# A change to a kernel

A Trainium2 kernel in raw Bass. Each change is traced through the code before it is run; then its result is given, and at the end why.

## The inputs

From the reference program:

~~~python
D_MODEL = 1024
BATCH = 1
SEQ = 256
DEPTH = 2
HEAD_DIM = 64
MIX_WIDTH = D_MODEL
N_HEADS_A = (MIX_WIDTH // 2) // (2 * HEAD_DIM)
DV_A = 2 * HEAD_DIM
N_HEADS_B = (MIX_WIDTH // 2) // HEAD_DIM
DILATED_PATTERNS = ((128, 1), (512, 4), (2048, 16))
N_HEADS_C = (MIX_WIDTH // 2) // HEAD_DIM
MOBA_BLOCK = 256
MOBA_TOPK = 3
MOBA_Q_CHUNK = 16
N_HEADS_D = (MIX_WIDTH // 2) // HEAD_DIM
FORGET_BIAS_INIT = 4.0
Q_BLOCK = 128
NUM_BUCKETS = 32
MAX_DISTANCE = 128
N_BIAS_HEADS = max(N_HEADS_A + N_HEADS_B, N_HEADS_C)
D_FF = -(-8 * D_MODEL // (3 * 256)) * 256
LN_EPS = 1e-5
DEEPNORM_ALPHA = (2 * DEPTH) ** 0.25
DEEPNORM_BETA = (8 * DEPTH) ** -0.25
ATTN_SCALE = HEAD_DIM ** -0.5
AB_SIZES = [N_HEADS_A * 2 * HEAD_DIM, N_HEADS_A * 2 * HEAD_DIM, N_HEADS_A * DV_A,
            N_HEADS_B * HEAD_DIM, N_HEADS_B * HEAD_DIM, N_HEADS_B * HEAD_DIM]
CD_SIZES = [N_HEADS_C * HEAD_DIM] * 3 + [N_HEADS_D * HEAD_DIM] * 3 + [N_HEADS_D]
IN_AB = sum(AB_SIZES)
def setup_inputs(seed=0):
    out = dict(first_inputs(seed))
    for name, value in second_inputs(seed + 1).items():
        if name != "x":
            out[name + "_2"] = value
    return out
def setup_inputs(seed=0):
    import zlib
    import numpy as np
    out = dict(_drawn_inputs(seed))
    spreads = {}
    factors = {'b_ada': 2.987,
     'diff_subln_g': 8.0,
     'forget_b': 24.696,
     'ssd_conv_b_2': 3.359,
     's5_a_re_2': 64.0,
     's5_b_re_2': 2.892,
     's5_b_im_2': 2.887,
     's5_c_re_2': 2.883,
     's5_c_im_2': 2.886,
     's5_b_glu_2': 8.0,
     'attn_q_norm_2': 8.0,
     'attn_k_norm_2': 8.0,
     'attn_rel_bias_2': 8.0,
     'pool_scale_2': 3.12}
    for name, (base, spread) in spreads.items():
        noise = np.random.default_rng([zlib.crc32(name.encode()), seed]).standard_normal(out[name].shape)
        drawn = base * np.exp(spread * noise) if base else spread * noise
        out[name] = jnp.asarray(drawn.astype(out[name].dtype))
    for name, factor in factors.items():
        out[name] = (out[name] * factor).astype(out[name].dtype)
    return out
~~~

## The kernel

This version passes the check below. Parts that the changes do not touch are left out, as marked.

~~~python
from contextlib import ExitStack
import numpy as np
import concourse.bass as bass
from concourse import mybir
F32 = mybir.dt.float32
F32R = mybir.dt.float32r
BF16 = mybir.dt.bfloat16
ACT = mybir.ActivationFunctionType
ALU = mybir.AluOpType
AX = mybir.AxisListType
P = 128
T = 256
TT = T // P
D = 1024
KC = D // P
# ... lines 16 to 30 left out
_PHASES = [("ab", 12), ("o_ab", 4), ("ff0", 33), ("cd", 12), ("o_cd", 4), ("ff1", 33), ("f1a", 33), ("even", 8),
# ... lines 32 to 37 left out
PROJ = {"ab": 0, "cd": 12, "even": 24, "odd": 32}
TR = {n: i for i, n in enumerate(["ab", "o_ab", "ff0", "cd", "o_cd", "ff1", "f1a", "even", "o_even", "f2a", "f1b",
                                  "odd", "o_odd", "f2b"])}
SUMS = {n: i for i, n in enumerate(["o_ab", "ff0", "o_cd", "ff1", "f1a", "o_even", "f2a", "f1b", "o_odd", "f2b"])}
FFN = {n: i for i, n in enumerate(["ff0", "ff1", "f1a", "f2a", "f1b", "f2b"])}
# ... lines 43 to 68 left out
def build_program(nc, a, out):
    ctx = ExitStack()
    with ctx:
# ... lines 72 to 75 left out
        bank = [ctx.enter_context(nc.psum_tensor(f"bank{i}", [P, 512], F32)) for i in range(8)]
# ... lines 77 to 81 left out
        hH = sb("hH", [P, KC, T], F32R)
        hL = sb("hL", [P, KC, T], F32R)
# ... lines 84 to 129 left out
        pW = {"ab": (gate1[:, 1, 0:512], gate1[:, 1, 512:768]), "cd": (carve(late, 4096, 512), carve(late, 4608, 256)),
# ... lines 131 to 139 left out
        ada_out = [sem(f"ada_out{i}") for i in range(2)]
# ... lines 141 to 153 left out
        def ev(name):
            if name not in events:
                events[name] = sem("e_" + name)
            return events[name]
# ... lines 158 to 172 left out
        for l, s in ((0, "a"), (1, "b")):
            for f in ("1", "2"):
                ffn_w[f"f{f}{s}"] = (a[f"ffn{f}_w_gate_2"][l], 0, a[f"ffn{f}_w_up_2"][l], 0, a[f"ffn{f}_w_down_2"][l])
        o_w = {"o_ab": a["w_o"][0], "o_cd": a["w_o"][1], "o_even": a["even_w_out_2"][0], "o_odd": a["odd_w_out_2"][0]}
        EVEN_COLS = [512 + 256 * i for i in range(4)] + [1544, 1800, 0, 256]
        ODD_COLS = [1536, 1792, 0, 512, 256, 768, 1024, 1280]
        toep = nc.dram_tensor("toep_scratch", [28, TOEP], F32, kind="Internal")
        def blocks(z):
            return z.rearrange("p (b t) -> p b t", t=P)
        def backwards(z):
            return blocks(z)[:, :, ::-1]
        def toep_tile(row, heads):
            return bass.AP(toep, row * TOEP, [[1, P], [TOEP, heads], [1, T]])
        HEADS = {
            "ab": [(h, 64 * m, 128 * h, 128, h, 128 * h) for h in range(4) for m in range(2)]
            + [(4 + b // 2, 64 * (b % 2), 512 + 64 * b, 64, 4 + b, 512 + 64 * b) for b in range(8)],
            "cd": [(h // 2, 64 * (h % 2), 64 * h, 64, h, 64 * h) for h in range(8)]
            + [(4 + h // 2, 64 * (h % 2), 512 + 64 * h, 64, None, 512 + 64 * h) for h in range(8)],
            "odd": [(h // 2, 64 * (h % 2), 64 * h, 64, h, 64 * h) for h in range(8)],
        }
        PAIR0 = {"ab": 0, "cd": 8, "odd": 16}
        def copies(name, p):
# ... lines 195 to 205 stand in the diff
        BUSY = {"ff0": (8, 9), "cd": (5, 5), "ff1": (8, 9), "f1a": (4, 9), "even": (0, 6)}
        BUSY_BANK = {n: 4 if n in ("ff0", "ff1") else 0 for n in TR}
        ADA_STEPS = ({2: [(1, 2, 0, 4)], 3: [(1, 2, 4, 8)], 4: [(0, 2, 0, 4)], 5: [(0, 2, 4, 8)],
                      6: [(1, 3, 0, 5)], 7: [(1, 3, 5, 8)], 8: [(0, 3, 0, 3)], 9: [(0, 3, 3, 6)], 10: [(0, 3, 6, 8)],
                      11: [(1, 4, 0, 4)], 12: [(1, 4, 4, 8)], 14: [(1, 5, 0, 3)], 15: [(1, 5, 3, 6)], 16: [(1, 5, 6, 8)]},
                     {s + 4 * i: [(0, 6 + i, *((0, 3), (3, 6), (6, 8))[s - 2])] for s in (2, 3, 4) for i in range(2)})
        ADA_TURN = ({4: (1, 2), 6: (0, 2), 8: (1, 3), 11: (0, 3), 13: (1, 4)}, {5: (0, 6), 9: (0, 7)})
        ADA_DONE = ({5: (1, 2), 7: (0, 2), 9: (1, 3), 12: (0, 3), 13: (1, 4)}, {6: (0, 6), 10: (0, 7)})
        ADA_LAST = (1, 5)
        BEFORE_RMS = ("f1a", "f2a", "f1b", "f2b")
        RMS = {n: i for i, n in enumerate(["f1a", "even", "f2a", "f1b", "odd", "f2b"])}
        RFFN = {n: i for i, n in enumerate(["f1a", "f2a", "f1b", "f2b"])}
        ones_col = ones[:, 0:1]
        mx = carve(small, 0, 3, 2)
        sums = carve(small, 8, 4, 2)
        rs = carve(small, 16, 4, 2)
        stat = carve(small, 24, 2, 16)
        mv = carve(small, 56, 2, 2)
        std = carve(small, 60, 2)
        rstd = carve(small, 62, 2)
        lam = carve(small, 64, 8)
        hstat = carve(small, 72, 2, 16)
# ... lines 228 to 294 left out
        for name in TR:
            TRD[name] = n_groups
            n_groups += {"o_ab": 2, "o_cd": 0, "o_even": 0, "o_odd": 0}.get(name, 4)
        T32 = {"ab": 0, "cd": 2, "even": 4, "o_even": 6, "f2a": 10, "f1b": 14, "f2b": 18}
        T32_ODD = {"ab": 0, "ff0": 2, "cd": 6, "ff1": 8, "f1a": 12, "even": 16}
        NORMED = {"ff0": 0, "ff1": 1, "f1a": 2}
        LN_TR = {0: "ff0", 1: "cd", 2: "ff1", 3: "f1a"}
        XPART = {n: i for i, n in enumerate(["even", "f2a", "f1b", "odd", "f2b"])}
# ... lines 303 to 313 left out
        def even_pe(pe, mm, cols_unit, part, rows_half, rows_last, narrow, row_bc, keep_busy, turn_tile):
# ... lines 315 to 326 left out
            def lags():
                for n in range(16):
                    m, q = n // 4, 32 * (n % 4)
                    for at, (lo, size) in enumerate(((0, 32), (32, 96))):
# ... lines 331 to 349 left out
            def y_pair(p):
# ... lines 351 to 353 left out
                for i in range(2):
                    w, c = W[:, p % 2, i, :], slice(P * p + HD * i, P * p + HD * i + HD)
# ... lines 356 to 376 left out
            def states(h):
                pe.wait_ge(ev("s5_states"), h + 1)
                for j in range(CHUNK):
                    for ri in range(2):
                        for i in range(8):
                            q, at = 32 * (i % 4), (i // 4 * CHUNK + j) * CHUNKS
                            back = slice(CHUNKS * i, CHUNKS * i + CHUNKS - 1)
# ... lines 384 to 393 left out
            def out_half(u, tt):
                if tt == 0:
                    pe.wait_ge(tl_ready, 4 * TR["o_even"] + u + 1)
                    pe.wait_ge(lo_ready, o0 + u + (LO0 + 1))
                last = rows_half((o0 + u) % RING, hH, hL, 2 * u, tt, u == 0, False, "o_even")
# ... lines 399 to 415 left out
            for tt in range(TT):
                for i, src in enumerate((cumT, dtT)):
# ... lines 418 to 457 left out
            keep_busy(2, 10)
# ... lines 459 to 462 left out
            keep_busy(0, 6)
# ... lines 464 to 467 left out
            keep_busy(0, 5)
# ... lines 469 to 481 left out
            pe.wait_ge(tl_ready, 4 * TR["o_even"] + 4)
            rows_last(o0 + 2, (hH, hL, 4), (hH, hL, 6), "o_even", "f2a")
# ... lines 484 to 584 left out
        def even_dve(dve, step, split_py, lower_part):
# ... lines 586 to 660 left out
            for i in range(2):
                r = slice(HD * i, HD * i + HD)
# ... lines 663 to 734 left out
            lower_part(TR["o_even"], 0)
            normed(1)
            scan(1)
            lower_part(TR["o_even"], 1)
# ... lines 739 to 743 left out
            for o in range(4):
# ... lines 745 to 748 left out
                if o == 3:
                    lower_part(TR["o_even"], 2)
            lower_part(TR["o_even"], 3)
            split_py(o0 + 4)
        def odd_pe(pe, mm, toks_unit, cols_unit, part, rows_half, row_bc, pair_scores, pair_turn, pair_values, turn_tile):
            n0, o0, G0, ready = START["odd"], START["o_odd"], PAIR0["odd"], 4 * TR["o_odd"]
# ... lines 755 to 775 left out
            rows_of = ((aH, aL, 0), (hH, hL, 6), (hH, hL, 0), (hH, hL, 2))
# ... lines 777 to 832 left out
        def odd_act(act_e, A, step, split_py, row_copy, pair_probs, pair_copy, pair_out, pair_direct):
# ... lines 834 to 867 left out
            for g, c in enumerate((2, 3, 6, 7)):
# ... lines 869 to 881 left out
            A(hH[:, 6:8, :], t32[:, 6:8, :], ACT.Copy).then_inc(th_ready, 1)
# ... lines 883 to 885 left out
            A(hH[:, 0, :], t32[:, 0, :], ACT.Copy)
# ... lines 887 to 894 left out
        def odd_dve(dve, step, split_py, pair_maxima, pair_normalise, lower_parked, lower_direct):
            TTn, TS = dve.tensor_tensor, dve.tensor_scalar
            n0, o0, first = START["odd"], START["o_odd"], 4 * TR["o_odd"]
# ... lines 898 to 966 left out
        def pooling(pool, step):
            pool.wait_ge(ev("pool_cols"), 2)
            src, at = uTo, 0
            for n, dst in enumerate((pool_s[0], pool_s[1], pool_s[2], pool_s[0])):
# ... lines 971 to 974 left out
            for g, (w, z) in enumerate(zip(POOL_WINDOWS, pooled)):
# ... lines 976 to 980 left out
        def _(sp):
# ... lines 982 to 986 left out
            def half_unit(u, half, src):
                dst, k = raw[:, u, :].rearrange("p (k c) -> p k c", k=KC), KC // 2 * half
                sp.dma_start(dst[:, k:k + KC // 2, :], src[:, k:k + KC // 2, :]).then_inc(raw_full[u], 16)
# ... lines 990 to 997 left out
            def straight(name, units, first=0):
                for u, src in enumerate(units[first:], first):
# ... lines 1000 to 1011 left out
                gate_up((n0 + 1) % RING, n0 + 1, 1, 0)
                with sp.Fori(1, FC - 1) as i:
                    n = i * 3 + (n0 - 1)
                    gate_up((n0 + 2) % RING, n, 0, i * UC)
                    gate_up((n0 + 3) % RING, n + 1, 1, i * UC)
                    unit((n0 + 4) % RING, n + 2, row_unit(wd, i * UC - UC))
                gate_up((n0 + 29) % RING, n0 + 29, 0, FF - UC)
                gate_up((n0 + 30) % RING, n0 + 30, 1, FF - UC)
                unit((n0 + 31) % RING, n0 + 31, row_unit(wd, FF - 2 * UC))
                unit((n0 + 32) % RING, n0 + 32, row_unit(wd, FF - UC))
            def first_ada(b):
                for half in range(2):
                    at = KC // 2 * half
                    src = a["w_ada"][0][P * at:P * at + D // 2, 512 * FIRST_COLS[b]:512 * FIRST_COLS[b] + 512]
                    sp.dma_start(first_raw[b][half], src.rearrange("(k p) c -> p k c", p=P))\
                        .then_inc(ev(f"ada_in{b}{half}"), 16)
            sp.dma_start(rows_c, a["c"].rearrange("o (k p) -> (o k) p", p=P)).then_inc(ev("first_in"), 16)
            sp.dma_start(ident[:], a["k_ident"]).then_inc(ev("first_in"), 16)
            first_ada(0)
            first_ada(1)
            ab_units = [col_unit(a["w_in_ab"][0], 1536 * (u // 6) + 256 * (u // 3 % 2) + 512 * (u % 3)) for u in range(12)]
            x_in = a["x"][0].rearrange("(a p) d -> p a d", p=P)
            sp.dma_start(x[:, :, 0:512], x_in[:, :, 0:512]).then_inc(ev("x_in0"), 16)
# ... lines 1035 to 1040 stand in the diff
            sp.wait_ge(ev("first_hi"), EARLY)
            for u in range(EARLY):
                half_unit(u, 1, ab_units[u])
            straight("ab", ab_units, EARLY)
            straight("o_ab", [row_unit(o_w["o_ab"], UC * u) for u in range(4)])
            ffn("ff0")
            qkv("cd", a["w_in_cd"][0])
            straight("o_cd", [row_unit(o_w["o_cd"], UC * u) for u in range(4)])
            ffn("ff1")
            ffn("f1a")
            straight("even", [col_unit(a["even_w_in_2"][0], c) for c in EVEN_COLS])
            straight("o_even", [row_unit(o_w["o_even"], UC * u) for u in range(4)])
            ffn("f2a")
            ffn("f1b")
            straight("odd", [col_unit(a["odd_w_in_2"][0], c) for c in ODD_COLS])
            straight("o_odd", [row_unit(o_w["o_odd"], UC * u) for u in (2, 3, 0, 1)])
            ffn("f2b")
            for n, (tt, h) in enumerate(((0, 0), (0, 1), (1, 0), (1, 1))):
                c = slice(512 * h, 512 * h + 512)
                sp.wait_ge(ev("x_final"), n + 1)
                sp.dma_start(out[0][P * tt:P * tt + P, c], x[:, tt, c]).then_inc(out_done, 16)
            sp.wait_ge(out_done, 64)
        @block.gpsimd
        def _(pool):
# ... lines 1065 to 1088 left out
            pool.wait_ge(ev("toep_rows"), 2)
# ... lines 1090 to 1107 left out
            for l in range(2):
                pool.wait_ge(nat_ready, 2 * TR[("o_ab", "o_cd")[l]] + 2)
# ... lines 1110 to 1130 left out
            for ri, c in enumerate(("s5_c_re_2", "s5_c_im_2")):
# ... lines 1132 to 1146 left out
            for q in range(4):
                r = slice(32 * q, 32 * q + 32)
# ... lines 1149 to 1176 left out
            for j in range(CHUNK):
                k = CHUNK - 1 - j
                pr, pi = (z.unsqueeze(2).to_broadcast([P, 16, 16]) for z in power(k)) if k else (None, None)
                for ri, (one, two, op) in enumerate(((bb[:, 0], bb[:, 1], ALU.subtract), (bb[:, 1], bb[:, 0], ALU.add))):
# ... lines 1181 to 1183 left out
                    for g in range(2):
                        r, c = slice(64 * g, 64 * g + 64), slice(32 * j + 16 * g, 32 * j + 16 * g + 16)
# ... lines 1186 to 1194 left out
            for k in range(1, CHUNK + 1):
                pr, pi = (z.unsqueeze(2).to_broadcast([P, 16, 32]) for z in power(k))
                for ri, (one, two, op) in enumerate(((CT0[:, 0], CT0[:, 1], ALU.add), (CT0[:, 1], CT0[:, 0], ALU.subtract))):
# ... lines 1198 to 1216 left out
            pool.wait_ge(nat_ready, 2 * TR["f2a"] + 2)
# ... lines 1218 to 1224 left out
        def _(act_e):
# ... lines 1226 to 1233 left out
            def split_py(n):
                split(n % RING, n, n // RING + 1)
            def split_half(u, half):
                at = slice(UNIT // 2 * half, UNIT // 2 * half + UNIT // 2)
                act_e.wait_ge(raw_full[u], 16 * half + 16)
                A(wH[:, u, at], raw[:, u, at], ACT.Copy).then_inc(hi_ready if half else ev("first_hi"), 1)
            def ada_evac(slot, cnt, gdst=None, cdst=None, b=None):
                act_e.wait_ge(ada_mm[slot], cnt + 2)
                if gdst is not None:
                    A(gdst, bank[b or 7][:], ACT.Copy, bias=1.0).then_inc(ada_out[slot], 1)
                else:
                    A(cdst, bank[b or (0, 3)[slot]][:, 0:4], ACT.Copy).then_inc(ada_out[slot], 1)
            def upper_part(name, g):
# ... lines 1247 to 1250 left out
                A(hH[:, 2 * g:2 * g + 2, :], t32[:, 2 * g:2 * g + 2, :], ACT.Copy).then_inc(th_ready, 1)
            def pair_probs(name, p):
                for m in range(2):
                    act_e.wait_ge(s_max, 2 * (PAIR0[name] + p) + m + 1)
                    for tt, (lo, hi) in enumerate(((0, 128), (128, 384))):
# ... lines 1256 to 1277 left out
            def pair_direct(name, p, c, b):
                act_e.wait_ge(o_ready, PAIR0[name] + p + 1)
                return A(blocks(hH[:, c, :]), backwards(bank[b][:, 0:T]), ACT.Copy)
            def transposed(name, scale=None, offset=0.0, groups=4, direct=False, first=0):
                for g in range(first, groups):
# ... lines 1283 to 1293 left out
                    for c in (2 * g, 2 * g + 1):
                        last = A(blocks(hH[:, c, :]), order(bank[TURN_BANK[name][g]][:, (c % 2) * T:(c % 2) * T + T]), ACT.Copy,
                                 scale=scale(c) if scale else 1.0)
                    last.then_inc(th_ready, 1)
            def mixer(name, o, l):
# ... lines 1299 to 1309 left out
                def upper_turned(g):
                    act_e.wait_ge(tr_done, TRD[o] + g + 1)
                    for c in (2 * g, 2 * g + 1):
                        last = A(blocks(hH[:, c, :] if g else aH[:, c, :]), backwards(bank[O_BANK[g]][:, (c % 2) * T:(c % 2) * T + T]), ACT.Copy,
                                 scale=cols[:, C_SUBLN:C_SUBLN + 1])
                    last.then_inc(th_ready, 1)
                def upper_parked(c, size, whole):
                    at = PARKED[name][c]
                    last = A(hH[:, c:c + size, :], t32[:, at:at + size, :], ACT.Copy)
# ... lines 1319 to 1330 left out
                for s in range(STEPS):
# ... lines 1332 to 1388 left out
            def ffn(name, with_ada=False):
# ... lines 1390 to 1453 left out
                if name == "f1a":
                    drive_weights(7)
                    hidden(FC - 1, hH[:, 0:2, :])
                split_py(n0 + 33)
                if name != "f1a":
                    hidden(FC - 1, hH[:, 0:2, :])
# ... lines 1460 to 1492 left out
            def upper_piece(tt, half):
                c, t = slice(4 * half, 4 * half + 4), slice(tt * P, tt * P + P)
                A(hH[:, c, t], tF[:, c, t], ACT.Copy).then_inc(th_ready, 1)
# ... lines 1496 to 1517 left out
            def square(name, tt):
                if name == "f1a":
                    act_e.wait_ge(ev("x_done"), 7 + tt)
                else:
                    act_e.wait_ge(nat_ready, 2 * TR[name] + tt + 1)
# ... lines 1523 to 1542 left out
            for at, src in ((C_FF1, a["ffn1_norm_2"]), (C_MIX, a["mix_norm_2"]), (C_FF2, a["ffn2_norm_2"]),
                            (C_CONVB, a["ssd_conv_b_2"]), (C_CONVW, a["ssd_conv_w_2"][0]), (C_SSDN, a["ssd_norm_2"]),
                            (C_GLUB, a["s5_b_glu_2"]), (C_PSCALE, a["pool_scale_2"]), (C_SUBLN, a["diff_subln_g"])):
                n = int(np.prod(src.shape)) // P
                load(rows[at:at + n, :], src.rearrange("a (k p) -> (a k) p", p=P))
            load(rows[C_S5D:C_S5D + 4, :], a["s5_d_2"][0].rearrange("(m g) i -> m (g i)", m=4))
            for at, src in ((C_QN, a["attn_q_norm_2"]), (C_KN, a["attn_k_norm_2"])):
                load(rows[at:at + 1, 0:HD], src)
                load(rows[at:at + 1, HD:P], src)
            load(rowC[0:16, :], a["s5_a_re_2"][0].rearrange("(n g) p -> n (g p)", g=2))
            load(rowC[16:32, :], a["s5_a_im_2"][0].rearrange("(n g) p -> n (g p)", g=2))
            load(rowL[0:32, :], a["ln_g"].rearrange("l n (k p) -> (l n k) p", p=P))
            load(rowL[32:64, :], a["ln_b"].rearrange("l n (k p) -> (l n k) p", p=P))
            load(dt2, a["s5_log_dt_2"][0].rearrange("(n g) -> n g", g=2))
            def first_ada(b):
                ada_evac(b % 2, b // 2, cdst=adaC[:, 0, 4 * FIRST_COLS[b]:4 * FIRST_COLS[b] + 4])
            def modulated(half):
                act_e.wait_ge(ev("scale_ready"), half + 1)
                transposed("ab", lambda c: adaC[:, 0, 8 + c:9 + c], lambda c: adaC[:, 0, c:c + 1], first=2 * half, groups=2 * half + 2)
            first_ada(0)
            split_half(0, 0)
            first_ada(1)
            modulated(0)
# ... lines 1566 to 1577 stand in the diff
                joined = lambda at, e: (lambda c: lnS[:, e, at + c:at + c + 1])
                if l == 1:
                    transposed(p, joined(0, 1), joined(8, 1))
                    split_py(START[p] + 2)
                mixer(p, o, l)
                normed(f, e)
                ffn(f, with_ada=(l == 0))
                if l == 0:
                    root(1, 0)
                    root(1, 1)
                    split_py(START["cd"] + 1)
                e += 2
            for l, (f1, p, o, f2) in enumerate((("f1a", "even", "o_even", "f2a"), ("f1b", "odd", "o_odd", "f2b"))):
                by_gain = lambda at, l=l: (lambda c: cols[:, at + 8 * l + c:at + 8 * l + c + 1])
                if l == 0:
                    normed(f1, 3)
                    square(f1, 0)
                    square(f1, 1)
                    step(A(small[:, 139:140], eps_ln, ACT.Silu))
                else:
                    rms_pieces(f1, START[f1] + 1)
                ffn(f1)
                rms_turned(p, by_gain(C_MIX), l == 1)
# ... lines 1601 to 1608 left out
        def _(dve):
# ... lines 1610 to 1616 left out
            def split_py(n):
                split(n % RING, n)
            def split_half(u, half):
                at = slice(UNIT // 2 * half, UNIT // 2 * half + UNIT // 2)
                dve.wait_ge(hi_ready if half else ev("first_hi"), u + 1)
                TTn(wL[:, u, at], raw[:, u, at], wH[:, u, at].bitcast(F32), ALU.subtract).then_inc(lo_ready if half else ev("first_lo"), 1)
            def modulated(half):
                r, g = TR["ab"], 2 * half
                dve.wait_ge(ada_out[0], half + 2)
                dve.wait_ge(ada_out[1], half + 2)
# ... lines 1627 to 1629 left out
                dve.wait_ge(tr_done, TRD["ab"] + g + 1)
                for c in (2 * g, 2 * g + 1):
                    last = TS(t32[:, c, :], bank[TURN_BANK["ab"][g]][:, (c % 2) * T:(c % 2) * T + T], adaC[:, 0, 8 + c:9 + c],
                              adaC[:, 0, c:c + 1], ALU.mult, ALU.add)
                last.then_inc(t32_ready, 1)
                if half == 0:
                    split_half(0, 0)
                lower_part(r, g)
                lower_part(r, g + 1)
                split_half(1, half)
            def split_quarters(n):
                dve.wait_ge(hi_ready, n + 1)
                for half, done in enumerate((ev("lo_half"), lo_ready)):
                    at = slice(UNIT // 2 * half, UNIT // 2 * half + UNIT // 2)
# ... lines 1644 to 1668 left out
            def lower_part(r, g):
                dve.wait_ge(th_ready, 4 * r + g + 1)
                TTn(hL[:, 2 * g:2 * g + 2, :], t32[:, 2 * g:2 * g + 2, :], hH[:, 2 * g:2 * g + 2, :].bitcast(F32),
                    ALU.subtract).then_inc(tl_ready, 1)
            def transposed(name, scale=None, offset=None, whole=True, groups=4, direct=False):
                r, base = TR[name], TRD[name]
                if direct:
                    for g in range(groups):
                        dve.wait_ge(th_ready, 4 * r + g + 1)
                        for c in (2 * g, 2 * g + 1):
                            src, upper_c = bank[TURN_BANK[name][g]][:, (c % 2) * T:(c % 2) * T + T], hH[:, c, :].bitcast(F32)
                            if scale:
                                last = STT(hL[:, c, :], src, scale(c), upper_c, ALU.mult, ALU.subtract)
                            else:
                                last = TTn(blocks(hL[:, c, :]), backwards(src), blocks(upper_c), ALU.subtract)
# ... lines 1684 to 1705 left out
            def pair_maxima(name, p, banks):
# ... lines 1707 to 1710 left out
                for m, (_, _, _, _, b, _) in enumerate(HEADS[name][2 * p:2 * p + 2]):
# ... lines 1712 to 1715 left out
                    for tt, (lo, hi, bb) in enumerate(((0, 128, b0), (128, 384, b1))):
# ... lines 1717 to 1720 left out
            def pair_normalise(name, p):
# ... lines 1722 to 1724 left out
                if shared_values(name, p):
                    step(STT(rs[:, r + 1, :], rs[:, r + 1, :], neg_lam, sums[:, 0, :], ALU.mult, ALU.mult))
                    for tt, (lo, hi) in enumerate(((0, 128), (128, 384))):
                        last = STT(sW[:, 0, lo:hi], sW[:, 1, lo:hi], rs[:, r + 1, tt:tt + 1], sW[:, 0, lo:hi], ALU.mult, ALU.add)
                else:
                    for m in range(2):
                        for tt, (lo, hi) in enumerate(((0, 128), (128, 384))):
                            last = TS(sW[:, m, lo:hi], sW[:, m, lo:hi], rs[:, r + m, tt:tt + 1], None, ALU.mult)
                last.then_inc(p_ready, 1)
            def lower_parked(ready, c, size, at):
                dve.wait_ge(th_ready, ready + 1)
                return TTn(hL[:, c:c + size, :], t32[:, at:at + size, :], hH[:, c:c + size, :].bitcast(F32), ALU.subtract)
            def lower_direct(c, b):
                return TTn(blocks(hL[:, c, :]), backwards(bank[b][:, 0:T]), blocks(hH[:, c, :].bitcast(F32)), ALU.subtract)
            def mixer(name, o, l):
                n0, G0 = START[name], PAIR0[name]
                def lower_turned(g):
                    dve.wait_ge(th_ready, 4 * TR[o] + g + 1)
                    for c in (2 * g, 2 * g + 1):
                        high, low = (hH[:, c, :], hL[:, c, :]) if g else (aH[:, c, :], aL[:, c, :])
# ... lines 1745 to 1772 left out
                for s in range(STEPS):
# ... lines 1774 to 1804 left out
                else:
                    for g in range(2):
                        lower_parked(4 * TR[o] + g, 2 * g, 2, 2 * g).then_inc(tl_ready, 1)
                lower_parked(4 * TR[o] + 2, 4, 1, PARKED[name][4])
                lower_direct(5, 3).then_inc(tl_ready, 1)
                dve.wait_ge(tl_ready, 4 * TR[o] + 3)
# ... lines 1811 to 1821 left out
                dve.wait_ge(th_ready, 4 * TR[o] + 4)
                lower_direct(7, 3).then_inc(tl_ready, 1)
                dve.wait_ge(tl_ready, 4 * TR[o] + 4)
                dve.sem_inc(o_done, 1)
                dve.sem_inc(nat_ready, 2)
            def ffn(name, with_ada=False):
# ... lines 1828 to 1882 left out
                hidden(FC - 1, hH[:, 0:2, :], hL[:, 0:2, :])
# ... lines 1884 to 1889 left out
            def layer_norm(e, gate, y, first=None):
                def gated(tt, h):
                    y_in(tt, h, y)
                    at = slice(512 * h, 512 * h + 512)
# ... lines 1894 to 1898 left out
                for tt in range(TT):
                    for h in range(2):
                        at = slice(512 * h, 512 * h + 512)
                        if tt == 0:
                            dve.wait_ge(ada_out[0], (4, 6, 8, 10)[e] + h)
# ... lines 1904 to 1914 left out
                    if (e, tt) == (0, 0):
                        dve.wait_ge(ada_out[1], 7)
# ... lines 1917 to 1945 left out
            def lower_piece(name, tt, half):
                c, t = slice(4 * half, 4 * half + 4), slice(tt * P, tt * P + P)
                dve.wait_ge(th_ready, 4 * TR[name] + 2 * tt + half + 1)
                TTn(hL[:, c, t], tF[:, c, t], hH[:, c, t].bitcast(F32), ALU.subtract).then_inc(tl_ready, 1)
            def rms_piece(name, tt, half, gain):
                g, c, t = 2 * tt + half, slice(4 * half, 4 * half + 4), slice(tt * P, tt * P + P)
# ... lines 1952 to 1984 left out
            for s, k in ((lo_ready, LO0), (unit_used, USED0), (proj_evac, EVAC0), (nat_ready, 2), (ada_mm[0], 1),
                         (ada_mm[1], 1), (ada_out[0], 1), (ada_out[1], 1)):
# ... lines 1987 to 1989 left out
            dve.memset(first_b[:, 1:4, :], 0.0).then_inc(ev("first_b_zero"), 1)
            dve.memset(ones[:], 1.0)
            dve.memset(eps_rms, RMS_EPS)
            dve.memset(zeros[:], 0.0).then_inc(ev("consts"), 1)
            dve.memset(ada_b[:], 0.0)
            dve.wait_ge(ev("silc"), 1)
            dve.wait_ge(ev("first_b0"), 16)
            ada(0, 0, 0)
            dve.wait_ge(ev("first_b"), 16)
            ada(1, 0, 1)
            dve.wait_ge(setup_in, 16 * SETUP_LOADS)
            dve.wait_ge(ev("rows_in"), 16 * ROW_LOADS)
            dve.tensor_copy(rowC[32:48, :].rearrange("n (g p) -> n g p", g=2), dt2.unsqueeze(2).to_broadcast([16, 2, HD]))\
                .then_inc(ev("dt_rows"), 1)
            modulated(0)
            dve.wait_ge(ev("toep_mm"), 1)
            TTn(toepA, bank[1][0:20, 0:TOEP], addc, ALU.add).then_inc(ev("toep_rows"), 1)
            dve.tensor_copy(toepE[:, 0:128], relrow[:, 256:257].to_broadcast([8, 128]))
            step(dve.memset(toepE[:, 383:384], 0.0))
            dve.tensor_copy(toepE[:, 128:383], relrow[:, 255:0:-1]).then_inc(ev("toep_rows"), 1)
            dve.tensor_tensor_reduce(out=lamrow[:, 0:64], in0=lamrow[:, 0:64], in1=lamrow[:, 64:128], scale=1.0,
                                     scalar=0.0, op0=ALU.mult, op1=ALU.add, accum_out=lam[0:1, 0:1])
# ... lines 2012 to 2017 stand in the diff
            ada(1, 1, 3)
            dve.wait_ge(ev("cols_tr"), 1)
            dve.tensor_copy(lnC[:], bank[2][:, 176:240])
            dve.tensor_copy(colC[:], bank[2][:, 128:176]).then_inc(ev("cols_ready"), 1)
            step(dve.tensor_copy(cols[:], bank[2][:, 0:NCOL]))
            TS(cols[:, C_SUBLN:C_SUBLN + 1], cols[:, C_SUBLN:C_SUBLN + 1], 1.0 - LAMBDA_INIT, None, ALU.mult)
# ... lines 2024 to 2032 stand in the diff
                dve.wait_ge(ev("s5_dt"), 1)
                step(TTn(th, dt, ai, ALU.mult))
                step(TS(t10, th, 1.0 / (2.0 * np.pi), ROUND_MAGIC, ALU.mult, ALU.add))
                step(TS(t10, t10, ROUND_MAGIC, None, ALU.subtract))
                step(STT(r, t10, -TWO_PI_PARTS[0], th, ALU.mult, ALU.add))
                step(STT(r, t10, -TWO_PI_PARTS[1], r, ALU.mult, ALU.add))
                step(STT(r, t10, -TWO_PI_PARTS[2], r, ALU.mult, ALU.add))
                step(TS(r, r, 3.1415925, -3.1415925, ALU.min, ALU.max))
                step(TTn(th, dt, ar, ALU.mult))
                dve.sem_inc(ev("s5_angle"), 1)
            def s5_factors():
                dve.wait_ge(ev("s5_sin"), 3)
                step(TTn(t10, sh, sh, ALU.mult))
                step(TS(co, t10, -2.0, 1.0, ALU.mult, ALU.add))
                step(TTn(t10, mag, co, ALU.mult))
                step(TS(t10, t10, -1.0, None, ALU.add))
                step(TTn(t11, mag, si, ALU.mult))
                step(TTn(th, ar, ar, ALU.mult))
                step(TTn(r, ai, ai, ALU.mult))
                step(TTn(th, th, r, ALU.add))
                step(dve.reciprocal(t5, th))
                step(TTn(th, t10, ar, ALU.mult))
# ... lines 2055 to 2098 left out
            for l, (p, o, f) in enumerate((("ab", "o_ab", "ff0"), ("cd", "o_cd", "ff1"))):
# ... lines 2100 to 2102 left out
                if l == 0:
                    dve.wait_ge(ada_out[1], 15)
# ... lines 2105 to 2107 left out
            for l, (f1, p, o, f2) in enumerate((("f1a", "even", "o_even", "f2a"), ("f1b", "odd", "o_odd", "f2b"))):
# ... lines 2109 to 2122 left out
        def _(pe):
# ... lines 2124 to 2133 left out
            def cols_unit(slot, n, dst, name=None):
                H, L = unit_in(slot, n)
                for ft, k in by_pairs() if name else by_halves():
                    if name and ft == 0 and k % 2 == 0:
                        pe.wait_ge(tl_ready, 4 * TR[name] + k // 2 + 1)
                    wh, wl = H[:, k, ft * P:ft * P + P], L[:, k, ft * P:ft * P + P]
                    for i, (w, h) in enumerate(((wh, hH), (wh, hL), (wl, hH))):
                        last = mm(dst[:, ft * T:ft * T + T], w, h[:, k, :], start=opens(name, ft, k, i),
                                  stop=(k == KC - 1 and i == 2), skip_group_check=True)
                last.then_inc(unit_used, 1)
            def toks_unit(slot, n, dst, name=None):
                H, L = unit_in(slot, n)
                for tt, k in by_pairs() if name else by_halves():
                    if name and tt == 0 and k % 2 == 0:
                        pe.wait_ge(tl_ready, 4 * TR[name] + k // 2 + 1)
                    hh, hl = hH[:, k, tt * P:tt * P + P], hL[:, k, tt * P:tt * P + P]
                    for i, (h, w) in enumerate(((hh, H), (hh, L), (hl, H))):
# ... lines 2151 to 2153 left out
            def part(slot, n, dst, tokens, lo, hi, name=None):
                if lo == 0:
                    pe.wait_ge(lo_ready, n + (LO0 + 1))
                H, L = (w[:, slot, :].rearrange("p (k c) -> p k c", k=KC) for w in (wH, wL))
                for half, k in (by_pairs() if name else by_halves())[lo:hi]:
                    at, out_c = slice(half * P, half * P + P), slice(half * T, half * T + T)
                    if name and half == 0 and k % 2 == 0:
                        pe.wait_ge(tl_ready, 4 * TR[name] + k // 2 + 1)
                    if tokens:
                        pairs = ((hH[:, k, at], H[:, k, :]), (hH[:, k, at], L[:, k, :]), (hL[:, k, at], H[:, k, :]))
                    else:
                        pairs = ((H[:, k, at], hH[:, k, :]), (H[:, k, at], hL[:, k, :]), (L[:, k, at], hH[:, k, :]))
                    for i, (w, z) in enumerate(pairs):
# ... lines 2167 to 2169 left out
            def rows_half(slot, H, L, k0, tt, start, stop, name=None, sides=(0, 1)):
                wh, wl = (w[:, slot, :].rearrange("p (k c) -> p k c", k=2) for w in (wH, wL))
                for h in sides:
                    for k in range(2):
                        c = slice(512 * h, 512 * h + 512)
                        ah, al = (z[:, k0 + k, tt * P:tt * P + P] for z in (H, L))
                        for i, (s, w) in enumerate(((ah, wh), (ah, wl), (al, wh))):
# ... lines 2177 to 2181 left out
            def rows_unit(slot, n, H, L, k0, start):
                pe.wait_ge(lo_ready, n + (LO0 + 1))
                rows_half(slot, H, L, k0, 0, start, False)
                rows_half(slot, H, L, k0, 1, start, False).then_inc(unit_used, 1)
# ... lines 2186 to 2196 left out
            def ada(l, slot, cnt, gate, b=None):
                pe.wait_ge(ada_step[slot], cnt * 8 + 8)
                pe.wait_ge(ada_out[slot], cnt + 1)
# ... lines 2200 to 2207 left out
            def keep_busy(b, count):
                for _ in range(count):
                    mm(bank[b][:], zeros[:, 0:128], zeros[:, 128:640], start=True, stop=True, skip_group_check=True)
            def turn_tile(name, tt):
                if tt and name in XPART:
                    pe.wait_ge(x_part, XPART[name] + 1)
                else:
                    pe.wait_ge(nat_ready, 2 * TR[name] + tt + 1)
                for k in range(KC):
# ... lines 2217 to 2220 left out
                    if tt and k == 4 and name in XPART:
                        pe.wait_ge(nat_ready, 2 * TR[name] + 2)
# ... lines 2223 to 2225 left out
            def turn_columns(half):
                pe.wait_ge(ev(f"x_in{half}"), 16)
                for tt in range(TT):
                    for k in range(KC // 2 * half, KC // 2 * half + KC // 2):
                        at = (k % 2) * T + tt * P
                        last = pe.transpose(bank[TURN_BANK["ab"][k // 2]][:, at:at + P], x[:, tt, k * P:k * P + P], ident[:])
                        if tt and k % 2:
                            last.then_inc(tr_done, 1)
            def transposed(name):
                busy = BUSY[name] if name in BUSY else (0, 0)
                if name == "cd":
                    keep_busy(TURN_BANK[name][0], busy[0])
                    turn_tile(name, 0)
                turn_tile(name, 1)
                keep_busy(BUSY_BANK[name], busy[1])
# ... lines 2241 to 2245 left out
            def split_ready(name):
                pe.wait_ge(tl_ready, 4 * TR[name] + 4)
# ... lines 2248 to 2253 left out
            def pair_scores(name, p, banks, forget=False):
# ... lines 2255 to 2261 left out
                for lo, hi, keys in ((0, 128, P), (128, 384, T)):
                    for (tile, base, _, _, _, _), b in zip(heads, banks):
                        q, k = qT[base:base + HD, tile, :], kT[base:base + HD, tile, :]
                        at = slice(0, P) if lo == 0 else slice(P, T)
# ... lines 2266 to 2284 left out
            def pair_values(name, p, b):
                pe.wait_ge(pT_copied, copies(name, p + 1))
                heads, (w0, w1), oz = HEADS[name][2 * p:2 * p + 2], pW[name], bank[b]
                if shared_values(name, p):
                    c = slice(heads[0][2], heads[0][2] + P)
# ... lines 2290 to 2293 left out
                for m, (_, _, vc, _, _, _) in enumerate(heads):
                    mm(oz[HD * m:HD * m + HD, 0:T], v[:, 0, vc:vc + HD], w0[:, T * m:T * m + T], start=True, stop=False, skip_group_check=True)
                for m, (_, _, vc, _, _, _) in enumerate(heads):
                    last = mm(oz[HD * m:HD * m + HD, P:T], v[:, 1, vc:vc + HD], w1[:, P * m:P * m + P], start=False, stop=True, skip_group_check=True)
                last.then_inc(o_ready, 1)
            def mixer(name, o, l):
# ... lines 2300 to 2323 left out
                    pe.wait_ge(ev("sub_part"), 3)
                    for tt in range(TT):
                        for k in (2 * g, 2 * g + 1):
                            at = (k % 2) * T + tt * P
                            last = pe.transpose(bank[O_BANK[g]][:, at:at + P], nat[:, tt, k * P:k * P + P], ident[:])
                    last.then_inc(tr_done, 1)
                def out_half(u, tt, sides=(0, 1)):
                    n = n0 + 12 + u
                    if tt == 0:
                        pe.wait_ge(tl_ready, 4 * TR[o] + u + (2 if l == 0 and u == 0 and sides == (1,) else 1))
                        pe.wait_ge(lo_ready, n + (LO0 + 1))
                    high, low = (aH, aL) if l == 0 and u == 0 else (hH, hL)
                    last = rows_half(n % RING, high, low, 2 * u, tt, u == 0, u == 3, o, sides)
                    if tt == 1 and sides[-1] == 1:
                        last.then_inc(unit_used, 1)
                def ada_turn(slot, cnt, b):
                    ada(l, slot, cnt, slot == 0, b)
                def half_unit(u, half):
                    if half:
                        pe.wait_ge(lo_ready, u + (LO0 + 1))
                    else:
                        pe.wait_ge(ev("first_lo"), u + 1)
                    H, L = (w[:, u, :].rearrange("p (k c) -> p k c", k=KC) for w in (wH, wL))
# ... lines 2347 to 2373 stand in the diff
                if l == 1:
                    pe.wait_ge(t32_ready, T32["cd"] + 2)
                    pe.wait_ge(t32_odd, T32_ODD["cd"] + 2)
                    narrow(0).then_inc(ev("fd_mm"), 1)
                dense(16 if l else 32, LEAD[l])
                for s in range(STEPS):
                    p = s // 2
                    if s % 2 == 0:
                        if p >= 1:
                            turn(p - 1)
                        scores(p)
                    elif p >= 1:
                        values(p - 1)
                    if l == 0 and s == 12:
                        evacuated(10)
                        turn_o(0)
                        turn_o(1)
                    dense(LEAD[l] + 12 * s, LEAD[l] + 12 * s + 12)
                    if l == 1 and s == 5:
                        pe.wait_ge(ev("fd_abs"), 1)
                    if l == 0 and s in (6, 8, 11):
                        pe.wait_ge(ada_out[0 if s == 8 else 1], 5 if s == 11 else 4)
# ... lines 2396 to 2402 left out
                if l == 0:
                    pe.wait_ge(ada_out[0], 5)
                evacuated(11)
                out_half(0, 1)
                if l == 0:
                    pe.wait_ge(ada_out[1], 6)
# ... lines 2409 to 2422 left out
            def ffn(name, after=None, with_ada=False):
                n0, f, ready = START[name], 11 * FFN[name], 4 * TR[name]
                def half_unit(slot, half, tt, lo_second=None):
                    H, L = (w[:, slot, :].rearrange("p (k c) -> p k c", k=4) for w in (wH, wL))
                    for k in range(4):
                        if k == 2 and lo_second:
                            pe.wait_ge(lo_ready, lo_second)
                        c, t = 4 * half + k, slice(tt * P, tt * P + P)
                        for i, (h, w) in enumerate(((hH[:, c, t], H), (hH[:, c, t], L), (hL[:, c, t], H))):
                            last = mm(bank[GU_BANK[tt]][:], h, w[:, k, :], start=(half == 0 and k == 0 and i == 0),
                                      stop=(half == 1 and k == 3 and i == 2), skip_group_check=True)
                    if tt == 1:
                        last.then_inc(unit_used, 1)
                    elif half == 1:
                        last.then_inc(gu_ready, 1)
                def turn_act(i):
                    pe.wait_ge(act_mul, i * 2 + (2 * f + 2))
                    for tt in range(TT):
                        for ft in range(2):
                            last = pe.transpose(bank[ACT_BANK][:, ft * T + tt * P:ft * T + tt * P + P], act[:, tt, ft * P:ft * P + P], ident[:])
                    last.then_inc(act_tr, 1)
                def lower_half(slot, n, i, weights=None):
                    pe.wait_ge(lo_ready, n + (LO0 + 1))
                    pe.wait_ge(act_mul, i * 2 + (2 * f - 1))
                    half_unit(slot, 0, 0)
# ... lines 2448 to 2450 left out
                    half_unit(slot, 0, 1)
                    if weights:
                        weights(1)
                def upper_half(slot, n, weights=None):
                    pe.wait_ge(lo_ready, n + (LO0 + 1))
                    half_unit(slot, 1, 0)
                    if weights:
                        weights(0)
                    half_unit(slot, 1, 1)
# ... lines 2460 to 2472 left out
                def gate_rows(tt):
                    if tt == 0:
                        pe.wait_ge(ada_out[1], 15)
                        ada(0, 0, 4, True, 7)
                if name not in XPART:
                    keep_busy(TURN_BANK[name][0], BUSY[name][0])
                    turn_tile(name, 0)
                    keep_busy(BUSY_BANK[name], BUSY[name][1])
                pe.wait_ge(lo_ready, n0 + (LO0 + 1))
                pe.wait_ge(tl_ready, ready + 1)
                half_unit(n0 % RING, 0, 0)
# ... lines 2484 to 2489 left out
                half_unit((n0 + 1) % RING, 1, 0, n0 + (LO0 + 2))
                pe.wait_ge(tl_ready, ready + 3)
                half_unit(n0 % RING, 0, 1)
                pe.wait_ge(tl_ready, ready + 4)
                half_unit((n0 + 1) % RING, 1, 1)
# ... lines 2495 to 2528 left out
                rows_half(b_slot, hH, hL, 0, 0, False, True, None, (0,))
                if with_ada:
                    ada(0, 0, 5, True, 7)
                rows_half(b_slot, hH, hL, 0, 0, False, True, None, (1,))
# ... lines 2533 to 2537 left out
                rows_half(b_slot, hH, hL, 0, 1, False, True, None, (0,))
                rows_half(b_slot, hH, hL, 0, 1, False, True, None, (1,)).then_inc(unit_used, 1)
# ... lines 2540 to 2557 left out
            def ada_late(b):
                pe.wait_ge(ada_step[1], b * 8 + 56)
                pe.wait_ge(ada_out[1], b + 7)
# ... lines 2561 to 2576 left out
            for l, (p, o, f) in enumerate((("ab", "o_ab", "ff0"), ("cd", "o_cd", "ff1"))):
# ... lines 2578 to 2581 left out
            for l, (f1, p, o, f2) in enumerate((("f1a", "even", "o_even", "f2a"), ("f1b", "odd", "o_odd", "f2b"))):
                ffn(f1, p)
                transposed(p)
                if l == 0:
                    even_pe(pe, mm, cols_unit, part, rows_half, rows_last, narrow, row_bc, keep_busy, turn_tile)
# ... lines 2587 to 2604 left out
~~~

## The check

Each version is built for the chip and then run in the instruction-level simulator with its race detector on. The run must end, and the outputs must be finite and agree with the reference within bounds. A version can fail by a data race, a semaphore race, a deadlock, NaN or inf, wrong values, a read of memory that it has not written, or a refusal by the build. The simulator fills memory that was never written with NaN and refuses most reads of bytes that still belong to an earlier tile. The race detector takes semaphore waits and drains, with what follows from them, as order. Queue order serves between TensorE's matmuls and transposes, except in the row-tile case below; on another engine it does not order a compute instruction's write after an earlier compute instruction's read, whatever the distance. It also counts as data races, when nothing orders them, two engines on one PSUM bank and 32-partition quadrant, reads included; two matmuls from different row tiles of one tiling mode into one bank and quadrant; and two Pool instructions in which different Q7 cores both read or both write the same 16 partitions, the cores being counted from each operand's start partition. A wait on an engine's compute instruction covers its earlier compute instructions. Most reads of SBUF or PSUM bytes last written under another tensor's name are refused, padding included.

## Change 1, to the kernel above

~~~diff
--- before.py
+++ after.py
@@ -195,11 +195,11 @@
             return {"ab": p if p <= 4 else 2 * p - 4, "cd": 12 + 2 * p, "odd": 28 + 2 * p}[name]
         def shared_values(name, p):
             return name == "ab" and p < 4
-        EARLY = 2
-        LEAD, STEPS = (36, 36), 13
+        EARLY = 3
+        LEAD, STEPS = (44, 36), 13
         PARKED = {"ab": {4: 2}, "cd": {p: p for p in range(5)}, "odd": {0: 0}}
         TURN_BANK = {n: (0, 1, 2, 3) if n in ("ff0", "ff1") else (2, 3, 6, 7) if n == "f2a" else (4, 6, 5, 7) if n in FFN
-                     else (4, 5, 6, 7) for n in TR}
+                     else (4, 5, 1, 7) if n == "ab" else (4, 5, 6, 7) for n in TR}
         GU_BANK, ACT_BANK = (4, 5), 6
         SUM_BANK = {n: (4, 5, 6, 7) if n in ("o_ab", "o_cd") else (0, 1, 4, 5) if n == "o_even" else (0, 1, 2, 3) for n in SUMS}
         O_BANK = (4, 5, 0, 1)
@@ -1035,6 +1035,7 @@
             half_unit(0, 0, ab_units[0])
             half_unit(1, 0, ab_units[1])
             first_ada(2)
+            half_unit(2, 0, ab_units[2])
             sp.dma_start(x[:, :, 512:D], x_in[:, :, 512:D]).then_inc(ev("x_in1"), 16)
             sp.wait_ge(ada_step[0], 8)
             first_ada(3)
@@ -1566,12 +1567,13 @@
             split_half(1, 0)
             act_e.wait_ge(ev("lam_part"), 1)
             A(lam[0:1, 2:4], lam[0:1, 0:2], ACT.Exp).then_inc(ev("lam_part"), 1)
+            split_half(2, 0)
             first_ada(2)
             split_half(0, 1)
             first_ada(3)
             modulated(1)
             split_half(1, 1)
-            split_py(2)
+            split_half(2, 1)
             act_e.wait_ge(ev("cols_ready"), 2)
             e = 0
             for l, (p, o, f) in enumerate((("ab", "o_ab", "ff0"), ("cd", "o_cd", "ff1"))):
@@ -2012,6 +2014,7 @@
             dve.tensor_tensor_reduce(out=lamrow[:, 128:192], in0=lamrow[:, 128:192], in1=lamrow[:, 192:256], scale=1.0,
                                      scalar=0.0, op0=ALU.mult, op1=ALU.add, accum_out=lam[0:1, 1:2]).then_inc(ev("lam_part"), 1)
             ada(0, 1, 2)
+            split_half(2, 0)
             dve.wait_ge(ev("lam_part"), 2)
             step(TTn(lam[0:1, 4:5], lam[0:1, 3:4], lam[0:1, 2:3], ALU.subtract))
             TS(lam[0:1, 5:6], lam[0:1, 4:5], -LAMBDA_INIT, None, ALU.add).then_inc(ev("lam_part"), 1)
@@ -2024,9 +2027,9 @@
             TS(cols[:, C_QN:C_QN + 1], cols[:, C_QN:C_QN + 1], ATTN_SCALE, None, ALU.mult).then_inc(ev("cols_ready"), 1)
             split_half(0, 1)
             modulated(1)
+            split_half(2, 1)
             dve.wait_ge(ev("lam_part"), 4)
             dve.tensor_copy(neg_lam, bank[1][:, 384:385])
-            split_py(2)
             ar, ai = colC[:, 0:16], colC[:, 16:32]
             co, si, fr, fi, mag, t5, dt, th, r, sh, t10, t11 = (s5c[:, n, :] for n in range(12))
             def s5_angle():
@@ -2347,27 +2350,31 @@
                     for pair in (2 * half, 2 * half + 1):
                         if u == 0:
                             pe.wait_ge(tl_ready, 4 * TR["ab"] + pair + 1)
-                        for ft in range(2):
+                        for half_at in range(2):
                             for k in (2 * pair, 2 * pair + 1):
-                                wh, wl = H[:, k, ft * P:ft * P + P], L[:, k, ft * P:ft * P + P]
-                                for i, (w, h) in enumerate(((wh, hH), (wh, hL), (wl, hH))):
-                                    last = mm(bank[4 + u][:, ft * T:ft * T + T], w, h[:, k, :], start=(ft == 0 and k == 0 and i == 0),
+                                cut = slice(half_at * P, half_at * P + P)
+                                if u == 2:
+                                    products = ((hH[:, k, cut], H[:, k, :]), (hH[:, k, cut], L[:, k, :]), (hL[:, k, cut], H[:, k, :]))
+                                else:
+                                    products = ((H[:, k, cut], hH[:, k, :]), (H[:, k, cut], hL[:, k, :]), (L[:, k, cut], hH[:, k, :]))
+                                for i, (w, z) in enumerate(products):
+                                    last = mm(bank[4 + u][:, half_at * T:half_at * T + T], w, z, start=(half_at == 0 and k == 0 and i == 0),
                                               stop=(k == KC - 1 and i == 2), skip_group_check=True)
                     if half:
                         last.then_inc(unit_used, 1)
                 if l == 0:
-                    for u in range(2):
+                    for u in range(3):
                         half_unit(u, 0)
+                    pe.wait_ge(ev("toep_rows"), 1)
                     turn_columns(1)
                     ada(0, 0, 1, False)
-                    pe.wait_ge(ev("toep_rows"), 1)
-                    keep_busy(1, 24)
+                    pe.wait_ge(ada_out[0], 3)
+                    keep_busy(0, 14)
                     ada(0, 1, 1, False)
+                    keep_busy(0, 10)
+                    half_unit(0, 1)
                     pe.wait_ge(ev("lam_part"), 3)
                     mm(bank[1][:, 384:385], ones[0:1, :], lam[0:1, 5:6], start=True, stop=True).then_inc(ev("lam_part"), 1)
-                    pe.wait_ge(ada_out[0], 3)
-                    keep_busy(0, 10)
-                    half_unit(0, 1)
                     half_unit(1, 1)
                 else:
                     dense(0, 16)
~~~

### Trace

1. The hunks, in order.
- Constants: `EARLY` 2 to 3; `LEAD` (36, 36) to (44, 36); `TURN_BANK["ab"]` (4, 5, 6, 7) to (4, 5, 1, 7).
- SP: `half_unit(2, 0, ab_units[2])` added: raw slot 2, `raw_full[2]`.
- ACT: `split_half(2, 0)` added; `split_py(2)` becomes `split_half(2, 1)`: `wH` slot 2, `first_hi`, `hi_ready`.
- DVE: `split_half(2, 0)` after `ada(0, 1, 2)`; `split_half(2, 1)` replaces `split_py(2)` and stands before the `neg_lam` copy: `wL` slot 2, `first_lo`, `lo_ready`.
- PE: `half_unit` gains a token form for u == 2 in bank 6; the `toep_rows` wait moves before `turn_columns(1)`; busy matmuls move from bank 1 to bank 0; `half_unit(0, 1)` moves before the lambda matmul.

2. SP and `raw_full[2]`. The first half adds 16. `sp.wait_ge(ev("first_hi"), EARLY)` now waits for 3, so the second half of slot 2 is issued only after ACT passed `raw_full[2] >= 16` and copied. The second half takes it to 32, and ACT waits `16 * half + 16` = 32. `straight("ab", ab_units, EARLY)` starts at 3, so unit 2 is not loaded twice. The two DMAs of unit 2 are not in flight together on that count. Whether `first_raw` overlaps raw slot 2 is decided in lines left out.

3. Split counters. ACT's `first_hi` runs 1, 2, 3 for u = 0, 1, 2; `hi_ready` runs 1, 2, 3 through `split_half(0, 1)`, `(1, 1)`, `(2, 1)`. DVE waits `first_hi >= u + 1`, and `hi_ready >= u + 1` for the second halves. DVE's `first_lo` runs u = 0, 1 inside `modulated(0)`, then 2. `lo_ready` runs u = 0, then u = 1 inside `modulated(1)`, then 2. PE waits `first_lo >= u + 1` and, for second halves, `lo_ready >= u + LO0 + 1`. Every count has its increments in one engine's order. This closes.

4. Could the earlier waits form a cycle? PE's `half_unit(2, 0)` needs `first_lo` 3. DVE gives it after the `toep_mm` wait and `ada(0, 1, 2)`. The old PE block waited for `toep_rows`, which itself needs `toep_mm`, without a Toeplitz matmul printed in that block, so that matmul comes earlier on PE. ACT's `split_half(2, 0)` needs only `lam_part` 1 and the SP load, and DVE gives `lam_part` 1 before `ada(0, 1, 2)`. Then PE's `ada(0, 0, 1, False)` gives ACT's `first_ada(2)` its matmul, and `ada_out[0]` reaches 3 (1 preset, two evacuations). PE's wait for 3 now precedes `ada(0, 1, 1, False)`; ACT's `first_ada(2)` needs nothing from that one. SP's second halves need `first_hi` 3, already given by then. No cycle appears.

5. Bank 0. `keep_busy(0, 14)` writes the bank that `ada_evac` reads for slot 0. `pe.wait_ge(ada_out[0], 3)` stands directly before it, so ACT's read is finished. The slot 1 chunk uses bank 3, so interleaving `ada(0, 1, 1, False)` is harmless. Closed by that wait.

6. Bank 1 as the turning bank of group 2. The Toeplitz result is read by `TTn(toepA, bank[1][0:20, 0:TOEP], ...)`, the first increment of `toep_rows`. PE waits for 1 before `turn_columns(1)`. The old code overwrote all of bank 1 with `keep_busy(1, 24)` at the same count, and now the transposes do so.

7. Does the lambda matmul destroy turned data? Group 2 fills columns 0 to 511: k = 5, tt = 1 covers 384 to 511, so column 384 is live. The matmul now follows `half_unit(0, 1)`, which waits `tl_ready` 3 and 4 for pairs 2 and 3. DVE posts 3 in `lower_part(r, 2)`, after its own `TS` reads of bank 1 and after `th_ready` 3 from ACT. All reads of group 2 are therefore finished. Moving the matmul is exactly what the bank change needs. The clearing of written-bits over the bank by `start=True`, as the Trainium skill's PSUM page describes, touches no open accumulation there. DVE does not wait for `lam_part` 4 until after `modulated(1)` and `split_half(2, 1)`, so this does not deadlock.

8. Bank 6. The old first write in this stretch was group 2 of `turn_columns(1)`, directly after `half_unit(1, 0)`. `half_unit(2, 0)` stands in the same place with an extra wait, and group 2 no longer uses bank 6. For u = 2, `ab_units` has u % 3 == 2, a values unit; the token form uses `hH[:, k, cut]` as stationary and 256 weight columns as moving, writing 256 columns per token tile. This matches the `tokens` branch of `part`. `hH` and `hL` for pairs 0 and 1 are ready, since u == 0 waited `tl_ready` 2 on the same queue.

9. What finishes unit 2? `half_unit(2, 0)` makes 8 of 16 pieces. The printed `dense(16 if l else 32, LEAD[l])` is not in the diff, so for layer 0 it runs 32 to 44, beginning at piece 0 of unit 2. Does this double the first half? That depends on whether the first matmul of a unit in `part` opens its group with `start=True`; the exact expression is left out. A normal opening clears the bits of the bank and overwrites, so the half is recomputed and the values stay right. The repeat costs time only, if the bank is the same or another free one.

10. The end of the step loop. For s = 12, `dense(188, 200)` passes 12 * 16 = 192 pieces, where the old bounds ended at exactly 192. Does it read a thirteenth unit? The body of `dense` lies in lines left out. A clip makes it harmless; without a clip it would run into the o_ab units. `STEPS` and a per-layer `LEAD` being set as tuning constants fit a clip, but nothing printed proves one.

11. The `neg_lam` read. Before, `split_py(2)` followed the copy, so a `lo_ready` wait for unit 2 covered the bank 1 read. Now `split_half(2, 1)` precedes it. The next PE write of bank 1 is likely in `scores(0)`, whose waits are left out; likely DVE's evacuations of projections come after the copy in its queue, and such a wait would cover it. This remains open on unseen lines.

12. Forecast. The semaphore counts, the moved bank 1 writes and the token form hold on the printed lines. Steps 9 to 11 leave doubts on hidden bodies: the overshoot at 200 ranks first, the `neg_lam` read second. The riskiest new access is the lambda matmul into column 384 of the turning bank, closed by `pe.wait_ge(tl_ready, 4 * TR["ab"] + pair + 1)` in `half_unit(0, 1)`. A pass is the more likely outcome.

Verdict before the run: it passes the check (chance of passing: 60 in 100).

### Result

The version failed with a data race.

~~~text
PsumBankConflict: PSUM bank conflict (core 0): PE WRITE(bank1) and the earlier DVE READ(bank1) both use PSUM bank 1, partitions 0-31, and nothing orders them: the earlier instruction is DVE instruction #72 and engine PE is only synchronized with DVE instructions through #71.
Prior Instruction I-2864 : DVE TensorCopy wait:S[e_lam_part]>=4 out=[dt.float32@s_small_set+138:[[512, 128], [1, 1]]] in=[dt.float32@bank1_set+384:[[512, 128], [1, 1]]] 
Current Instruction I-4950 :  PE Matmult out=[dt.float32@bank1_set:[[512, 128], [1, 128]]] in=[dt.float32@s_mix_set+665600:[[10368, 64], [1, 128]], dt.float32@s_mix_set+663552:[[10368, 64], [1, 128]]] start_tensor_calc=True stop_tensor_calc=True tile_size=(64, 128) tile_position=(64, 0) 
~~~

## Trying a fix

Step 11 left this open: DVE #72 is the `neg_lam` copy from bank 1, column 384, and PE's knowledge ends at #71, likely `split_half(2, 1)`, now ahead of it. The copy must again precede that split, so that PE's `lo_ready` wait for unit 2 covers the read.

~~~diff
--- before.py
+++ after.py
@@ -2028,7 +2028,7 @@
             split_half(0, 1)
             modulated(1)
-            split_half(2, 1)
             dve.wait_ge(ev("lam_part"), 4)
             dve.tensor_copy(neg_lam, bank[1][:, 384:385])
+            split_half(2, 1)
             ar, ai = colC[:, 0:16], colC[:, 16:32]
             co, si, fr, fi, mag, t5, dt, th, r, sh, t10, t11 = (s5c[:, n, :] for n in range(12))
~~~

The increment of `lo_ready` for unit 2 now follows the copy in DVE's queue, and likely `dense` waits for it before the first scores. No cycle arises: PE's lambda matmul needs `lam_part` 3 and, through `half_unit(0, 1)`, only `tl_ready` 4 and unit 0's split, all given by the end of `modulated(1)`. The counts stay the same. What remains is a hidden fault in unseen `dense`: the bound 200, or the repeated half of unit 2. Chance of passing: 85 in 100.

The patched version passed the check.

The run confirms that with the copy ahead of `split_half(2, 1)` the race is gone and nothing behind it fails, the bound 200 included; it was not run on a chip. The patch cures the fault by real order. It gives up only the early split: DVE now holds unit 2's second low half back until `lam_part` reaches 4. That #71 is the split follows from the printed order: the copy carries its own wait in the message, and the subtraction of `split_half(2, 1)` stands directly before it. That the wait for it lies in `dense` was a guess at left-out lines.

## Why change 1 failed

The rule is the check's: a wait on an engine's compute instruction covers its earlier compute instructions, not its later ones. Before the change `split_py(2)` followed the `neg_lam` copy, so the `lo_ready` increment for unit 2 came from a later DVE instruction than the read, and PE's wait for it, likely in `dense`, protected bank 1.

A chip has the same missing order. The Trainium skill's PSUM page says the hardware does not arbitrate: overlapping accesses raise `PSUM_COLLISION` and a colliding reader mostly gets wrong data, even at disjoint columns of the bank. The matmul in the message writes columns 0 to 127, and the printed bounds in `pair_scores` end at 384, so the harm shown is a collision and not an overwrite of column 384. Behind `split_half(2, 1)` the copy needs only `lam_part` 4, while PE has dense pieces first, so an actual overlap may be rare, and no run here shows one.

The trace in hindsight. Step 11 found the place and then let it go: "DVE's evacuations of projections come after the copy in its queue, and such a wait would cover it. This remains open on unseen lines." It leaned on another wait that no printed line shows, and in this mixer ACT evacuates the projections, not DVE. The hunk itself showed a release moved from behind a read to in front of it. That should have outweighed step 10's overshoot, which step 12 ranked first. The patched version keeps `LEAD` and the step loop, so that overshoot is no failure in the check.

Step 7 covered the earlier reads of bank 1 and the lambda write, not the read of its result. Step 12 named that lambda write as the riskiest access; the riskier one was the copy that reads it.

To carry over. When a change moves an instruction whose semaphore increment another engine waits on, list the accesses it used to follow in its queue. For each one now behind it, a later conflicting access on another engine must be ordered by some other wait, directly or through a chain of waits; in PSUM an access to the same bank and quadrant conflicts whatever its columns.
